# A change to a kernel

A Trainium2 kernel in Tile. Each change is traced through the code before it is run; then its result is given, and at the end why.

## The inputs

From the reference program:

~~~python
D_MODEL = 1024
BATCH = 1
SEQ = 128
DEPTH = 2
DEC_BATCH = 1
DEC_SEQ = 256
PAST_LEN = 128
GRID_W = 64
NA_HEADS = 8
NA_DH = 64
NA_ROWS = 8
NA_COLS = 16
NA_QCOL_BLOCK = 16
NA_KCOL_BLOCK = 32
DIFF_HEADS = 4
DIFF_DH = 64
RET_HEADS = 8
RET_DH = 64
RET_CHUNK = 128
LRU_WIDTH = 512
LRU_BLOCKS = 8
LRU_CONV = 4
LRU_C = 8.0
N_BRANCH = 4
BRANCH_W = 512
D_FF = 4 * D_MODEL
ROPE_BASE = 10000.0
QUERY_BLOCK = 128
EPS = 1e-6
NEG_INF = -1e30
NA_W = NA_HEADS * NA_DH
DIFF_QK_W = 2 * DIFF_HEADS * DIFF_DH
DIFF_V_W = DIFF_HEADS * 2 * DIFF_DH
RET_W = RET_HEADS * RET_DH
IN_WIDTHS = (NA_W, NA_W, NA_W, DIFF_QK_W, DIFF_QK_W, DIFF_V_W, RET_W, RET_W, RET_W, RET_W, LRU_WIDTH, LRU_WIDTH, N_BRANCH * D_MODEL)
IN_WIDTH = sum(IN_WIDTHS)
kernel_name = "hybrid_flow_backbone_ctx_prefix_step"
~~~

The reference program's inputs, by name, type and shape:

~~~text
x_prompt: float32 [1, 128, 1024]
x_sample: float32 [1, 256, 1024]
cache_na_k: float32 [1, 2, 8, 128, 64]
cache_na_v: float32 [1, 2, 8, 128, 64]
cache_diff_k: float32 [1, 2, 2, 4, 128, 64]
cache_diff_v: float32 [1, 2, 4, 128, 128]
state_ret_fwd: float32 [1, 2, 8, 64, 64]
state_ret_bwd: float32 [1, 2, 8, 64, 64]
state_lru_fwd: float32 [1, 2, 512]
state_lru_bwd: float32 [1, 2, 512]
c: float32 [1, 1024]
c_ctx: float32 [1024]
ada_w: float32 [2, 1024, 6144]
ada_b: float32 [2, 6144]
norm_mix_pre: float32 [2, 1024]
norm_mix_post: float32 [2, 1024]
norm_ffn_pre: float32 [2, 1024]
norm_ffn_post: float32 [2, 1024]
w_in: float32 [2, 1024, 10240]
na_rpb: float32 [2, 8, 15, 31]
diff_lq1: float32 [2, 64]
diff_lk1: float32 [2, 64]
diff_lq2: float32 [2, 64]
diff_lk2: float32 [2, 64]
diff_norm: float32 [2, 128]
ret_theta_fwd: float32 [2, 8]
ret_theta_bwd: float32 [2, 8]
ret_norm: float32 [2, 512]
lru_conv_w: float32 [2, 4, 512]
lru_conv_b: float32 [2, 512]
lru_wa_fwd: float32 [2, 8, 64, 64]
lru_ba_fwd: float32 [2, 512]
lru_wx_fwd: float32 [2, 8, 64, 64]
lru_bx_fwd: float32 [2, 512]
lru_lam_fwd: float32 [2, 512]
lru_wa_bwd: float32 [2, 8, 64, 64]
lru_ba_bwd: float32 [2, 512]
lru_wx_bwd: float32 [2, 8, 64, 64]
lru_bx_bwd: float32 [2, 512]
lru_lam_bwd: float32 [2, 512]
w_branch: float32 [2, 4, 512, 1024]
w_out: float32 [2, 1024, 1024]
mlp_w1: float32 [2, 1024, 4096]
mlp_w2: float32 [2, 4096, 1024]
~~~

## The kernel

This version passes the check below. Parts that the changes do not touch are left out, as marked.

~~~python
import math
from contextlib import ExitStack
import numpy as np
import concourse.bass as bass
import concourse.tile as tile
from concourse import mybir
from concourse._compat import with_exitstack
F32 = mybir.dt.float32
F32R = mybir.dt.float32r
AF = mybir.ActivationFunctionType
ALU = mybir.AluOpType
PSUM = bass.MemoryType.PSUM
DRAM = bass.MemoryType.DRAM
DEPTH = 2
D = 1024
KT = D // 128
NTOK = 384
# ... lines 18 to 21 left out
R_MIX, R_FFN, R_CB, R_CW, R_BAF, R_BXF, R_LF, R_BAB, R_BXB, R_LB, R_SF, R_SB, R_RN, R_DN, R_END = (
# ... lines 23 to 49 left out
class Clock:
    HOP = dict(PE=0.1, ACT=0.14, DVE=0.2, POOL=0.06, SP=0.0)
    def __init__(self):
        self.eng = dict(PE=0.0, ACT=0.0, DVE=0.0, POOL=0.0, SP=0.0, Q=0.0, DMA=0.0)
        self.read = {}
        self.ready, self.used, self.slots, self.by, self.free_at, self.parts = {}, {}, {}, {}, {}, {}
    def alloc(self, t, tag, bufs):
        live = self.slots.setdefault(tag, [])
# ... lines 58 to 76 left out
    def at(self, needs):
        return max((x if isinstance(x, float) else self.when(x, "") for x in needs), default=0.0)
# ... lines 79 to 82 left out
    def note(self, eng, cost, outs, ins, dma=0.0):
# ... lines 84 to 93 left out
        self.eng[eng] = e
# ... lines 95 to 114 left out
        self.clock, self.raw, self.key = clock, raw, key
# ... lines 116 to 149 left out
            return n / 600 * (aps[0].shape[0] / 128 if "tile_position" in k else 1)
# ... lines 151 to 157 left out
    for _ in gen:
        pass
@with_exitstack
def hybrid_flow_kernel(ctx: ExitStack, tc: tile.TileContext, I, O):
    nc = tc.nc
    cp = ctx.enter_context(tc.tile_pool(name="cp", bufs=1))
    wp = ctx.enter_context(tc.tile_pool(name="wp", bufs=1))
    sp = ctx.enter_context(tc.tile_pool(name="sp", bufs=1))
    ps = ctx.enter_context(tc.tile_pool(name="ps", bufs=1, space=PSUM))
    dp = ctx.enter_context(tc.tile_pool(name="dp", bufs=1, space=DRAM))
    ctx.enter_context(tc.manual_schedule())
    clock = Clock()
    ACT, DVE, POOL = (Engine(clock, e, k) for e, k in ((nc.scalar, "ACT"), (nc.vector, "DVE"), (nc.gpsimd, "POOL")))
    PE, SP = Engine(clock, nc.tensor, "PE"), Engine(clock, nc.sync, "SP")
    act, dve, pool, mm = ACT.activation, DVE, POOL, PE.matmul
    BUFS = {"raw": 2, "wh": 3, "wl": 3}
    def wtile(shape, dt, tag):
        return clock.alloc(wp.tile(shape, dt, tag=tag, name=tag, bufs=BUFS[tag]), tag, BUFS[tag])
    def stile(shape, tag, bufs, dt=F32):
        return clock.alloc(sp.tile(shape, dt, tag=tag, name=tag, bufs=bufs), tag, bufs)
# ... lines 178 to 181 left out
    def half():
        return stile([128, 512], "half", 6)
    def big():
        return stile([128, 1024], "big", 4)
    def small(n, tag="small", bufs=24):
        return stile([128, n], tag, bufs)
    NB = dict(y=6, mm=2)
    def bank(tag="y"):
        return clock.alloc(ps.tile([128, 512], F32, tag=tag, name=tag, bufs=NB[tag]), tag, NB[tag])
# ... lines 191 to 199 left out
    def load_x_tile(l, t):
        x = big()
        SP.dma_start(x, x_src(l, t))
        return x
    ada0 = []
    for t, tag, n in ((wp, "raw", 2), (wp, "raw", 2), (sp, "hh", 1), (sp, "hl", 1)):
        ada0.append(clock.alloc(t.tile([128, 3072 if t is sp else 2048], F32, tag=tag, name=tag, bufs=n), tag, n))
    ada0 = [b[:, c:c + 1024] for b in ada0 for c in range(0, b.shape[1], 1024)]
    def load_ada0(h, k):
        src = I["ada_w"][0, k * 128:(k + 1) * 128, 0:2048].rearrange("p (c h x) -> p h c x", c=2, h=2)[:, h]
        if h and 4 <= k < 7:
            b = [stile([128, 512], "v", 6) for _ in range(2)]
            for c in range(2):
                SP.dma_start(b[c], src[:, c])
            return b
        if h:
            b = stile([128, 1024], "sbd", 1) if k == 7 else wtile([128, 1024], F32, "wh" if k < 2 else "wl")
        else:
            b = ada0[k]
        SP.dma_start(b.rearrange("p (c x) -> p c x", c=2), src)
        return [b[:, 0:512], b[:, 512:1024]]
    def stage_mix_row(eng, r, l):
        eng.dma_start(r[R_MIX:R_MIX + 8], I["norm_mix_pre"][l].rearrange("(r c) -> r c", c=128))
    ada0_cols = [[load_ada0(0, 0)], []]
    ACT.dma_start(rp[0:8], I["c_ctx"].rearrange("(r c) -> r c", c=128))
    ACT.dma_start(rp[8:16], I["c"].rearrange("o (r c) -> (o r) c", c=128))
    ACT.dma_start(ident, I["const"][:, C_ID:C_ID + 128])
    ada0_cols[0].extend(load_ada0(0, k) for k in range(1, 4))
    X = [load_x_tile(0, 0)]
    ada0_cols[0].extend(load_ada0(0, k) for k in range(4, KT))
    rows0 = big()
    br0, R0 = rows0[:, 0:512], rows0[:, 512:1024]
    dve.memset(rows0, 0.0)
    stage_mix_row(POOL, row0, 0)
    for c in range(2):
        src = I["ada_b"][0, c * 1024:(c + 1) * 1024].rearrange("(h u x) -> u h x", h=2, u=2)
        for q in range(2):
            r = 64 * c + q
            POOL.dma_start(br0[r:r + 33:32].rearrange("u (h x) -> u h x", h=2), src)
    def transpose(out, in_, n=128):
        PE.transpose(out, in_, ident[0:n, 0:n])
    condT = cp.tile([128, KT, 32], F32, name="condT")
    dve.memset(condT, 0.0)
    acc0, pt = bank("mm"), bank("mm")
# ... lines 244 to 246 left out
    dve.tensor_scalar(th, th, 0.5, 0.5, op0=ALU.mult, op1=ALU.add)
    dve.tensor_mul(condT[:, :, 0:2].rearrange("p k q -> p q k"),
                   th.rearrange("p (q k) -> p q k", q=2), pt[:, 0:16].rearrange("p (q k) -> p q k", q=2))
    ones = cp.tile([128, 32], F32, name="ones")
    pool.memset(ones, 1.0)
    mhalf = cp.tile([128, 8], F32, name="mhalf")
    pool.memset(mhalf, -0.5)
    def rstd_(ss, n, width):
        v = small(n)
        dve.tensor_scalar(v, ss, 1.0 / width, EPS, op0=ALU.mult, op1=ALU.add)
# ... lines 257 to 259 left out
    xscr = dp.tile([NTOK, D], F32, name="xscr")
    gscr = {(l, g): dp.tile([2, D], F32, name=f"gscr{l}{g}") for l in range(DEPTH) for g in (1, 2)}
    def stage_rows(l):
        r = rowt[l] = tmp()[0:R_END, 0:128] if l else row0
        for i, (n, row, cnt) in enumerate((("norm_ffn_pre", R_FFN, 8), ("lru_conv_b", R_CB, 4),
# ... lines 265 to 268 left out
            s = I[n]
# ... lines 270 to 274 left out
            (SP if l else POOL).dma_start(r[row:row + cnt], s)
            if i % 2:
                yield
        if l:
            stage_mix_row(SP, r, l)
    rowt = {0: row0}
    def turn_rows(l, p, a=0, b=R_END):
# ... lines 282 to 285 left out
        dve.tensor_scalar(pp[:, a:e], pp[:, a:e], math.sqrt(D), None, op0=ALU.mult)
    def stage_params():
        yield from stage_rows(1)
# ... lines 289 to 291 left out
        for d, n in enumerate(("ret_theta_fwd", "ret_theta_bwd")):
            s = I[n]
            yield
            SP.dma_start(thv[:, :, d], bass.AP(tensor=s.tensor, offset=s.offset, ap=[[0, 128], [8, 2], [1, 8]]))
        dl = half().rearrange("p (i l c) -> p i l c", i=4, l=2)
        for i, n in enumerate(("diff_lq1", "diff_lk1", "diff_lq2", "diff_lk2")):
            s = I[n]
            if i % 2 == 0:
                yield
            SP.dma_start(dl[:, i], bass.AP(tensor=s.tensor, offset=s.offset, ap=[[0, 128], [64, 2], [1, 64]]))
        yield
        yield (rowt[1],)
        turn_rows(1, bank())
        y = scr[:, 48:96]
        ec = scr[:, 96:144]
        pool.memset(ec, math.e)
# ... lines 308 to 310 left out
        for l in range(DEPTH):
            for d, row in enumerate((R_LF, R_LB)):
# ... lines 313 to 322 left out
        dve.tensor_scalar(w, y, 1.0, None, op0=ALU.add)
# ... lines 324 to 329 left out
        dve.tensor_scalar(w, w, -1.0, None, op0=ALU.add)
# ... lines 331 to 336 left out
        dve.tensor_scalar(po, y, -1.0 / 6.0, 0.2, op0=ALU.mult, op1=ALU.add)
        for c in (-0.25, 1.0 / 3.0, -0.5, 1.0):
            dve.tensor_mul(po, po, y)
            dve.tensor_scalar(po, po, c, None, op0=ALU.add)
# ... lines 341 to 350 left out
        for l in range(DEPTH):
            for c in range(2):
                dve.tensor_mul(junk, dl[:, 2 * c, l], dl[:, 2 * c + 1, l])
                dve.tensor_reduce(e2[:, 2 * l + c:2 * l + c + 1], junk, mybir.AxisListType.X, ALU.add)
        pool.tensor_tensor(e2, ec[:, 0:4], e2, op=ALU.pow)
        yield (e2,)
        for l in range(DEPTH):
            pp = pps[l]
            li = 0.8 - 0.6 * math.exp(-0.3 * l)
            nlam = cp.tile([128, 1], F32, name=f"nlam{l}")
            dve.tensor_sub(nlam, e2[:, 2 * l + 1:2 * l + 2], e2[:, 2 * l:2 * l + 1])
            dve.tensor_scalar(nlam, nlam, -li, None, op0=ALU.add)
            hb = cp.tile([128, 24], F32, name=f"hb{l}")
            dve.tensor_scalar(hb, pp[:, R_BAF:R_BAF + 24], 0.5, None, op0=ALU.mult)
            dn = cp.tile([128, 1], F32, name=f"dn{l}")
            dve.tensor_scalar(dn, pp[:, R_DN:R_DN + 1], 1.0 - li, None, op0=ALU.mult)
            rn = cp.tile([128, 4], F32, name=f"rn{l}")
            dve.tensor_scalar(rn, pp[:, R_RN:R_RN + 4], 0.5, None, op0=ALU.mult)
            lg = lp[:, 16 * l:16 * l + 16].rearrange("p (d h) -> p d h", d=2)
            lgc = cp.tile([128, 2, 4], F32, name=f"lgc{l}")
            dve.tensor_copy(lgc[0:64], lg[0:64, :, 0::2])
            dve.tensor_copy(lgc[64:128], lg[64:128, :, 1::2])
            nlb = cp.tile([128, 8], F32, name=f"nlb{l}")
            dve.tensor_scalar(nlb, lg[:, 1], -1.0, None, op0=ALU.mult)
            zt = cp.tile([128, 8, 2], F32, name=f"zt{l}")
            for d, col in enumerate((C_ZF, C_ZB)):
                dve.tensor_scalar(zt[:, :, d], lg[:, d], cst[:, col:col + 1], None, op0=ALU.mult)
            act(zt, zt, AF.Exp)
            LP[l].update(nlam=nlam, hb=hb, dn=dn, rn=rn, lg=lg, nlb=nlb, lgc=lgc, zt=zt,
                         kl=lp[:, 32 + 8 * l:40 + 8 * l].rearrange("p (d j) -> p d j", d=2))
            yield
# ... lines 382 to 393 stand in the diff
            ld["pieces"].append(dict(load=ld, sl=sl, dims=dims, fn=fn, pre=pre, op=None, whole=False, home=None, late=False))
        loads.append(ld)
    def issue_loads(n):
        while state["load"] < min(n, len(loads)):
            i = state["load"]
            if i >= BUFS["raw"] and loads[i - BUFS["raw"]]["left"]:
                break
            ld = loads[i]
            raw = wtile([128, 2048], F32, "raw")
            ld["raw"] = ld["view"](raw)
            SP.dma_start(ld["raw"], ld["src"])
            state["load"] += 1
    def split(hi, lo, s, idle=None):
        t, n = clock.eng, _size(s)
        if t["DVE"] + n / 1920 + n / 960 < t["ACT"] + n / 1200:
            dve.tensor_copy(hi, s)
        else:
            act(hi, s, AF.Copy)
        r = clock.at((hi,))
        if idle is not None and max(t["POOL"], r) + 0.1 + n / 470 + idle < max(t["DVE"], r) + 0.07 + n / 960:
            pool.tensor_tensor(lo, s, hi, op=ALU.subtract)
        else:
            dve.tensor_sub(lo, s, hi)
    def half_of(v, n):
        if isinstance(v, list):
            return v[n]
        return v[:, n] if len(v.shape) == 3 else v[:, n * 512:(n + 1) * 512]
    def home_bia():
# ... lines 422 to 427 stand in the diff
            return [[stile([128, 392], t, n, F32R)[:, 0:256] for _ in range(4)] for t, n in tags]
        return home
    HOMES = [None, home_256((("setA_q", 4), ("setA_k", 4))), home_256((("setB_x", 4), ("setB_g", 4))),
             home_256((("acc", 8), ("acc", 8)))]
    def mark_first(pieces):
        for i, pc in enumerate(pieces):
            pc["home"], pc["late"] = HOMES[i], i > 0
    def ahead(i):
# ... lines 436 to 442 stand in the diff
            p = stream[state["split"]]
            ld = p["load"]
            if ld["raw"] is None:
                issue_loads(state["load"] + 1)
                if ld["raw"] is None:
                    break
            if p["sl"] is not None:
                s = p["sl"](ld["raw"])
                if p["home"]:
                    hi, lo = p["home"]()
                    for n in range(len(hi)):
                        split(hi[n], lo[n], half_of(s, n))
                else:
                    hi = p["dims"](wtile([128, 1024], F32R, "wh"))
                    lo = p["dims"](wtile([128, 1024], F32R, "wl"))
                    split(hi, lo, s, POOL_WHOLE)
                p["op"] = (hi, lo)
                ld["left"] -= 1
            state["split"] += 1
        issue_loads(len(loads))
    def prepare_steps(i, n, when):
        for j in range(i, n):
            pc = stream[j]
            ld = pc["load"]
            if state["split"] < j:
                yield lambda: None if state["split"] < j else 0.0
            issue_loads(len(loads))
            if not pc["home"]:
                yield lambda: None if not when() or state["split"] < j else clock.at((ld["raw"],))
                prepare(j)
                continue
            yield (ld["raw"],)
            hi, lo = pc["home"]()
            for n in range(len(hi)):
                split(hi[n], lo[n], half_of(pc["sl"](ld["raw"]), n), POOL_SMALL)
                yield (ld["raw"],)
            pc["op"] = (hi, lo)
            ld["left"] -= 1
            state["split"] += 1
    def later(gen, tag, cap=(0, 0)):
        task = dict(gen=gen, tag=tag, cap=cap, need=())
        if cap == (0, 0):
            active.append(task)
        else:
            queue.append(task)
    def advance(task):
        r = next(task["gen"], "end")
        if r == "end":
            active.remove(task)
        else:
            task["need"] = r or ()
# ... lines 494 to 513 stand in the diff
            if max(clock.eng["DVE"], clock.eng["ACT"]) > now + BACKLOG or clock.free("y", 6, 2) > now or state["held"] > 4:
                return
            need = task["need"]
            if need() if callable(need) else clock.at(need) <= now:
                advance(task)
    def drain_side(tag):
        while any(t["tag"] == tag for t in queue + active):
            admit()
            for task in list(active):
                if not callable(task["need"]) or task["need"]():
# ... lines 524 to 530 stand in the diff
            if i:
                prepare(ahead(i))
            if p["pre"]:
                p["pre"]()
            poll()
# ... lines 536 to 544 stand in the diff
            for j in range(i, i + n):
                stream[j]["op"] = None
            i += n
    def greedy(gens, rush=()):
        rush = dict(rush)
        def at(g, need):
            t = need() if callable(need) else clock.at(need)
            return math.inf if t is None else max(t - rush.get(g, 0.0), now)
        todo = [[g, next(g)] for g in gens]
        while todo:
            now = min(clock.eng["ACT"], clock.eng["DVE"])
            c = min(todo, key=lambda c: at(*c))
            r = next(c[0], "end")
            if r == "end":
                todo.remove(c)
            else:
                c[1] = r
    def tail_products(f, ops, done):
        for t in range(3):
# ... lines 564 to 566 left out
            for s, n in order:
                f(s, t, n, *ops[s])
                yield (clock.eng["PE"],)
                if s == 3:
                    done.append((t, n))
    def products(i, order, rd, f):
        for s, h in order:
            def need():
                if len(rd) <= h or stream[i + s]["op"] is None:
                    return None
                hi, lo = stream[i + s]["op"]
                return max(rd[h], clock.eng["PE"], clock.at((lo[-1] if isinstance(lo, list) else lo,)))
            yield need
            f(s, *stream[i + s]["op"])
    def hl_tiles():
        t = (stile([128, KT, NTOK], "hh", 1, F32R), stile([128, KT, NTOK], "hl", 1, F32R))
        clock.parts.update((x.name, KT) for x in t)
# ... lines 584 to 586 left out
    def square(v, s):
        if v.space == PSUM or clock.eng["ACT"] < clock.eng["DVE"]:
            act(stile([128, 512], "vctx", 1), v, AF.Square, accum_out=s)
        else:
            dve.scalar_tensor_tensor(stile([128, 512], "kctx", 1), v, 1.0, v, op0=ALU.mult, op1=ALU.mult, accum_out=s)
    def rstd_row(ss):
        v, r = small(1), small(1)
        dve.tensor_scalar(v, ss[:, 0:1], ss[:, 1:2], D * EPS, op0=ALU.add, op1=ALU.add)
        pool.tensor_tensor(r, v, mhalf[:, 0:1], op=ALU.pow)
        return r
    def post_norm(x, t, y, G, done):
# ... lines 598 to 600 left out
        for n in range(2):
            yield lambda n=n: clock.at((y[n],)) if (t, n) in done else None
            square(y[n], ss[:, n:n + 1])
            d.append(half())
# ... lines 605 to 610 left out
        for n in range(2):
            xs = halves(x)[n]
            dve.scalar_tensor_tensor(xs, d[n], r, xs, op0=ALU.mult, op1=ALU.add)
    def pre_norm_a(x, tag, out, banks=None):
# ... lines 615 to 621 left out
        xn = [half() for _ in range(2)]
        dve.tensor_scalar(xn[0], x[:, 0:512], r, None, op0=ALU.mult)
        act(xn[1], x[:, 512:1024], AF.Copy, scale=r)
        for n in range(2):
            yield (xn[n],)
            out.append(banks[n] if banks else bank(tag))
            for j in range(4):
                transpose(out[n][:, j * 128:(j + 1) * 128], xn[n][:, j * 128:(j + 1) * 128])
    def pre_norm_b(t, H, AB, ps_, rd):
# ... lines 631 to 633 left out
        for n in range(2):
            p = ps_[n]
            yield lambda n=n, p=p: clock.at((p, AB[n][0])) if n < len(AB) else None
            A, B = AB[n]
            hf = half()
            on_act = clock.eng["ACT"] < clock.eng["DVE"]
            for j in range(4):
                k = n * 4 + j
                s = slice(j * 128, (j + 1) * 128)
                if on_act:
                    act(hf[:, s], p[:, s], AF.Identity, scale=A[:, k, q:q + 1], bias=B[:, k, q:q + 1])
                else:
                    dve.tensor_scalar(hf[:, s], p[:, s], A[:, k, q:q + 1], B[:, k, q:q + 1], op0=ALU.mult, op1=ALU.add)
            hv = hf.rearrange("p (j c) -> p j c", j=4)
            yield (hf,)
            split(hh[:, n * 4:n * 4 + 4, dst], hl[:, n * 4:n * 4 + 4, dst], hv)
            rd.append(clock.at((hl,)))
    def pre_norm(x, t, H, AB, tag, rd):
# ... lines 652 to 713 stand in the diff
            dve.scalar_tensor_tensor(A[:, :, q], sc[:, :, q], 1.0, pp[:, row:row + 8], op0=ALU.add, op1=ALU.mult)
        return A
    def gain_tiles(l, g):
        G = []
        for q in range(2):
            G.append([stile([128, 512], "v", 6) for _ in range(2)])
            for n in range(2):
                s = gscr[l, g][q:q + 1, n * 512:(n + 1) * 512]
                SP.dma_start(G[q][n], s.to_broadcast([128, 512]))
        return G
    def triple(p, pairs):
        n = len(pairs)
        for i, (ah, al, bh, bl) in enumerate(pairs):
            mm(p, ah, bh, start=i == 0, stop=False)
            mm(p, ah, bl, start=False, stop=False)
            mm(p, al, bh, start=False, stop=i == n - 1)
            if i % 2:
                yield
    def add_proj_cm(l, c0, n, H, evac, pre=None):
        def piece(i):
            def fn(hi, lo):
                p = bank("mm")[:, 0:NTOK]
                hh, hl = H()
                yield from triple(p, [(hi[:, k], lo[:, k], hh[:, k], hl[:, k]) for k in range(KT)])
                evac(i, p)
            return fn
        for i in range(0, n, 2):
            src = I["w_in"][l][:, c0 + i * 128:c0 + i * 128 + 256].rearrange("(k p) c -> p k c", p=128)
            add_load(src, lambda raw: raw.rearrange("p (k c) -> p k c", k=KT),
                     [((lambda v, s=s: v[:, :, s * 128:(s + 1) * 128]),
                       (lambda t: t.rearrange("p (k c) -> p k c", k=KT)),
                       piece(i + s), pre if i + s == 0 else None) for s in range(2)])
    def add_proj_tm(l, c0, H, evac, first=False):
        st = {}
        def part(i, t, hi, lo):
            hh, hl = H()
            if i == 0:
                st[t] = bank()
                state["held"] += 1
            tk = slice(t * 128, (t + 1) * 128)
            p = st[t][:, (i % 2) * 256:(i % 2) * 256 + 256] if first else st[t]
            n, k0 = (4, (i // 2) * 4) if first else (2, i * 2)
            for kk in range(n):
                k = k0 + kk
                wh, wl = half_of(hi, kk), half_of(lo, kk)
                mm(p, hh[:, k, tk], wh, start=i + kk == 0, stop=False)
                mm(p, hl[:, k, tk], wh, start=False, stop=False)
                mm(p, hh[:, k, tk], wl, start=False, stop=i == 3 and kk == n - 1)
            if i == 3:
                evac(t, st[t])
                state["held"] -= 1
        def piece(kq):
            def fn(hi, lo):
                for t in range(3):
                    part(kq, t, hi, lo)
                    yield
            return fn
        for khalf in range(2):
            src = I["w_in"][l][khalf * 512:(khalf + 1) * 512, c0:c0 + 512].rearrange("(k p) c -> p k c", p=128)
# ... lines 773 to 778 left out
            add_load(src, lambda raw: raw.rearrange("p (k c) -> p k c", k=4),
                     [(*cut[s], piece(khalf * 2 + s), None) for s in range(2)])
        if first:
            mark_first(loads[-2]["pieces"] + loads[-1]["pieces"])
        return lambda i, t, rd: products(i, ((0, 0), (1, 0), (2, 1), (3, 1)), rd, lambda s, hi, lo: part(s, t, hi, lo))
    def add_layer(l):
        S = {}
        P = lambda k: LP[l][k]
        def vtile():
            return stile([128, 512], "v", 6)
        def heads(v, n):
            return v.rearrange("p (h d) -> p h d", h=n)
        def v_evac(name, out=None, n=8):
            S[name] = [None] * 3
            def ev(t, p):
# ... lines 794 to 796 left out
                if t == 0 and out is not None:
                    ACT.dma_start(out.rearrange("h t d -> t h d"), heads(v, n))
            return ev
        def load_ctx(kname, vname, comps):
            kr = half()
            if comps:
                POOL.dma_start(kr.rearrange("p (c h d) -> p c h d", c=2, h=4)[:, 0], I[kname][0, l, 0].rearrange("h t d -> t h d"))
                POOL.dma_start(kr.rearrange("p (c h d) -> p c h d", c=2, h=4)[:, 1], I[kname][0, l, 1].rearrange("h t d -> t h d"))
                vh = 4
            else:
                POOL.dma_start(heads(kr, 8), I[kname][0, l].rearrange("h t d -> t h d"))
                vh = 8
            vc = stile([128, 512], "vctx", 1)
            POOL.dma_start(heads(vc, vh), I[vname][0, l].rearrange("h t d -> t h d"))
            return kr, vc
        def ctx_task(key, kname, vname, comps):
            kr, vc = load_ctx(kname, vname, comps)
            yield (kr,)
            p = bank()
            for j in range(4):
                transpose(p[:, j * 128:(j + 1) * 128], kr[:, j * 128:(j + 1) * 128])
            kc = stile([128, 512], "kctx", 1).rearrange("p (j c) -> p j c", j=4)
            act(kc, p.rearrange("p (j c) -> p j c", j=4), AF.Copy)
            S[key] = kc, vc
        def key_out(tiles, outs):
            yield tiles
            p = bank()
            for j in range(4):
                transpose(p[:, j * 128:(j + 1) * 128], tiles[j][:, 0:128])
            ko = half()
            act(ko, p, AF.Copy)
            n = 8 // len(outs)
            for i, o in enumerate(outs):
# ... lines 830 to 842 left out
        def rope(x):
            p = bank()[:, 0:256]
# ... lines 845 to 853 left out
        def dq_evac(i, p):
# ... lines 855 to 857 left out
            if i == 0:
                lru_load()
                later(ctx_task("dctx", "cache_diff_k", "cache_diff_v", True), "yB")
            later(rope_task(t), "yB")
        def dk_evac(i, p):
# ... lines 863 to 865 left out
            later(rope_task(t), "yB")
            if i == 3:
                later(key_out(S["dk"], [O["df_k"][0, l, c].rearrange("h t d -> t h d") for c in range(2)]), "yB")
                for h in range(4):
                    later(diff_head(h), "yB", (4, 1))
                later(S["split_yB"](), "yB")
        def diff_head(h):
            pr, rb = h // 2, 64 * (h % 2)
            js = (pr, 2 + pr)
# ... lines 875 to 877 left out
            at = big()
            atv = at[:, 0:768].rearrange("p (b t c) -> p b t c", b=3, t=2)
            def combine(er):
# ... lines 881 to 886 left out
                dve.scalar_tensor_tensor(e0, e1, r1l, e0, op0=ALU.mult, op1=ALU.add)
                return e0
            def sample(t):
                er = []
                for c in range(2):
                    s = bank()[:, 0:384]
# ... lines 893 to 958 left out
            return stile([128, 392], "acc", 8)
# ... lines 960 to 1000 left out
        def lru_tile(j):
# ... lines 1002 to 1038 left out
            for d in range(2):
# ... lines 1040 to 1042 left out
                st = P("pp")[:, (R_SF, R_SB)[d] + j:(R_SF, R_SB)[d] + j + 1]
# ... lines 1044 to 1067 left out
        def rg_evac(j, p):
# ... lines 1069 to 1074 left out
            if j == 0:
                S["sbd"] = stile([128, 1024], "sbd", 1)
                pool.memset(S["sbd"], 0.0)
                sbd = S["sbd"].rearrange("p (d j c) -> p d j c", d=2, j=4)
# ... lines 1079 to 1095 left out
        def ret_pair(j):
# ... lines 1097 to 1138 left out
            sbd = S["sbd"].rearrange("p (d j c) -> p d j c", d=2, j=4)
# ... lines 1140 to 1285 left out
        acc, th = {}, {}
# ... lines 1287 to 1294 left out
        def add_gate_branch(bi, ykey, first, last):
# ... lines 1296 to 1308 left out
            def need_y():
                drain_side(ykey)
                if last:
                    drain_side("ada")
# ... lines 1313 to 1315 left out
            def piece(dd):
                def fn(hi, lo):
                    for s in range(2):
                        d = 2 * dd + s
                        p = bank("mm")[:, 0:NTOK]
                        c = slice(s * 128, (s + 1) * 128)
                        yield from triple(p, [(hi[:, k, c], lo[:, k, c], Y["h"][k], Y["l"][k]) for k in range(4)])
                        if first:
                            acc[d] = atile()[:, 0:NTOK]
                            dve.scalar_tensor_tensor(acc[d], th[d], 1.0, p, op0=ALU.add, op1=ALU.mult)
                        else:
                            t = th[d]
                            dve.scalar_tensor_tensor(t, t, 1.0, p, op0=ALU.add, op1=ALU.mult)
                            (dve if last else pool).tensor_tensor(acc[d], acc[d], t, op=ALU.add)
                    if dd == 3:
                        S["yfree"] = True
                    if last and dd == 2:
                        S["M"] = hl_tiles()
                    if last and dd >= 2:
                        for d in range(4) if dd == 2 else range(4, 8):
                            split_m(d)
                return fn
            for dq in range(2):
                add_proj_cm(l, 6144 + bi * 1024 + dq * 512, 4, H, lambda i, p, dq=dq: gate_evac(dq * 4 + i, p))
                src = I["w_branch"][l, bi][:, dq * 512:(dq + 1) * 512].rearrange("(k p) c -> p k c", p=128)
# ... lines 1341 to 1345 left out
        def out_mm(k, t, hi, lo, banks=(0, 1)):
# ... lines 1347 to 1353 left out
        def add_out():
            def piece(k):
                def fn(hi, lo):
                    if k == 0:
                        S["y"] = [[bank() for _ in range(2)] for _ in range(3)]
                    for t in range(3):
                        out_mm(k, t, hi, lo)
                        yield
                return fn
            for k in range(0, KT, 2):
                src = I["w_out"][l][k * 128:(k + 2) * 128].rearrange("(k p) c -> p k c", p=128)
                add_load(src, lambda raw: raw.rearrange("p (k c) -> p k c", k=2),
                         [((lambda v, s=s: v[:, s]), (lambda t: t), piece(k + s), None)
                          for s in range(2)])
            tail = loads[-2]["pieces"][0]
            tail["home"], loads[-2]["pieces"][1]["home"] = home_bia, home_sbd
            tail["whole"], tail["fn"] = True, out_tail
        def out_tail(i):
            prepare(i + 4)
            ops = [stream[i + s]["op"] for s in range(4)]
# ... lines 1374 to 1376 left out
            def rows_(t):
                yield from post_norm(S["X"][t], t, S["y"][t], S["G"], done)
                yield from pre_norm(S["X"][t], t, S["H2"], (S["A2"], S["B2"]), "y", rd[t])
            def ups(t):
# ... lines 1381 to 1383 left out
                def part(s, hi, lo):
                    if not p:
                        p.append(bank("mm"))
                    c = slice((s // 2) * 256, (s // 2) * 256 + 256)
                    for kk in range(4):
                        k = (s % 2) * 4 + kk
                        wh, wl = half_of(hi, kk), half_of(lo, kk)
                        mm(p[0][:, c], hh[:, k, tk], wh, start=s + kk == 0, stop=False)
                        mm(p[0][:, c], hl[:, k, tk], wh, start=False, stop=False)
                        mm(p[0][:, c], hh[:, k, tk], wl, start=False, stop=s == 3 and kk == 3)
                yield from products(i + 4, ((0, 0), (2, 0), (1, 1), (3, 1)), rd[t], part)
                p = p[0]
                yield (p,)
                r = half()
                act(r, p, AF.Relu)
                dve.tensor_mul(r, r, p)
                if t == 2:
                    later(turn(t, r, "mm"), "turn")
                else:
                    yield from turn(t, r, "y")
            def turn(t, r, tag):
                yield (r,)
                p = bank(tag)
# ... lines 1407 to 1409 left out
                if t < 2:
                    sh, sl = (stile([128, 640], "bia", 4, F32R)[:, 0:512] for _ in range(2))
                else:
                    b = stile([128, 1024], "sbd", 1, F32R)
                    sh, sl = b[:, 0:512], b[:, 512:1024]
                act(sh, p, AF.Copy)
                dve.tensor_sub(sl, p, sh)
                for f in range(4):
                    s_[f, t] = (sh[:, f * 128:(f + 1) * 128], sl[:, f * 128:(f + 1) * 128])
            tail = tail_products(lambda s, t, n, hi, lo: out_mm(KT - 4 + s, t, hi, lo, (n,)), ops, done)
# ... lines 1420 to 1422 left out
            S["z"] = [[bank() for _ in range(2)] for _ in range(3)]
            return 8
        s_ = {}
        def up_mm(p, tk, hi, lo):
            hh, hl = S["H2"]
            yield from triple(p[:, tk], [(hi[:, k], lo[:, k], hh[:, k, tk], hl[:, k, tk]) for k in range(KT)])
        def up_evac(f, p):
# ... lines 1430 to 1433 left out
            sh = stile([128, NTOK], "yh", 4, F32R)
            sl = stile([128, NTOK], "yl", 4, F32R)
            act(sh, r, AF.Copy)
            dve.tensor_sub(sl, r, sh)
            for t in range(3):
                s_[f, t] = (sh[:, t * 128:(t + 1) * 128], sl[:, t * 128:(t + 1) * 128])
        def down_mm(f, t, hi, lo, banks=(0, 1)):
            sh, sl = s_[f, t]
            for n in banks:
                p, wh, wl = S["z"][t][n], half_of(hi, n), half_of(lo, n)
                mm(p, sh, wh, start=f == 0, stop=False)
                mm(p, sl, wh, start=False, stop=False)
                mm(p, sh, wl, start=False, stop=f == 31)
        def add_mlp():
            def up(f):
                def fn(hi, lo):
                    p = bank("mm")
                    yield from up_mm(p, slice(0, NTOK), hi, lo)
                    up_evac(f, p)
                return fn
            def down(f):
                def fn(hi, lo):
                    for t in range(3):
                        down_mm(f, t, hi, lo)
                        yield
                return fn
            def w1(f):
                src = I["mlp_w1"][l][:, f * 128:f * 128 + 256].rearrange("(k p) c -> p k c", p=128)
                add_load(src, lambda raw: raw.rearrange("p (k c) -> p k c", k=KT),
                         [((lambda v, s=s: v[:, :, s * 128:(s + 1) * 128]),
                           (lambda t: t.rearrange("p (k c) -> p k c", k=KT)), up(f + s), None) for s in range(2)])
            def w2(f, pre=None):
                src = I["mlp_w2"][l][f * 128:f * 128 + 256].rearrange("(k p) c -> p k c", p=128)
                add_load(src, lambda raw: raw.rearrange("p (k c) -> p k c", k=2),
                         [((lambda v, s=s: v[:, s]), (lambda t: t), down(f + s), None if s else pre) for s in range(2)])
            n = len(loads)
            for f in (0, 2):
                w1(f)
            mark_first(loads[n]["pieces"] + loads[n + 1]["pieces"])
            for ld in loads[n:]:
                for s, pc in enumerate(ld["pieces"]):
                    pc["sl"] = lambda v, s=s: v[:, 4 * s:4 * s + 4]
                    pc["dims"] = lambda t: t.rearrange("p (k c) -> p k c", k=4)
            w1(4)
            w2(0, lambda: drain_side("turn"))
# ... lines 1479 to 1485 left out
            tail = loads[-2]["pieces"][0]
            tail["home"], loads[-2]["pieces"][1]["home"] = home_bia, home_sbd
            tail["whole"], tail["fn"] = True, mlp_tail
        def mlp_tail(i):
            drain_side("ada")
            prepare(i + 4)
            ops = [stream[i + s]["op"] for s in range(4) if i + s < len(stream)]
            done = []
            tail = tail_products(lambda s, t, n, hi, lo: down_mm(28 + s, t, hi, lo, (n,)), ops, done)
            nxt = layers[l + 1] if l + 1 < DEPTH else None
            if nxt is None:
                def out(t):
                    yield from post_norm(S["X"][t], t, S["z"][t], S["G2"], done)
                    dst = O["y_p"][0] if t == 0 else O["y_s"][0, (t - 1) * 128:t * 128]
                    SP.dma_start(dst, S["X"][t])
                greedy([tail] + [out(t) for t in range(3)])
                return 4
            H = nxt["S"]["H"] = hl_tiles()
            nxt["S"]["hst"] = stile([128, 8], "hst", 2)
            A, B = mix_cols(l + 1)
            rd = [[], [], []]
            def rows_(t):
                yield from post_norm(S["X"][t], t, S["z"][t], S["G2"], done)
                SP.dma_start(xscr[t * 128:(t + 1) * 128], S["X"][t])
                yield from pre_norm(S["X"][t], t, H, (A, B), "mm", rd[t])
# ... lines 1511 to 1522 left out
        add_proj_cm(l, col(9), 4, H, rg_evac)
        add_proj_tm(l, col(8), H, v_evac("rv"))
        add_gate_branch(1, "yB", True, False)
        add_proj_cm(l, col(6), 4, H, rq_evac)
        add_proj_cm(l, col(7), 4, H, rk_evac)
        add_gate_branch(3, "yD", False, False)
        add_proj_tm(l, col(2), H, v_evac("nv", O["na_v"][0, l], 8))
        add_proj_cm(l, col(0), 4, H, nq_evac)
        add_proj_cm(l, col(1), 4, H, nk_evac)
        add_gate_branch(2, "yC", False, False)
        add_gate_branch(0, "yA", False, True)
        add_out()
        n_mixer = len(loads)
        add_mlp()
        return dict(S=S, first=first, n_mixer=n_mixer)
    MOD = {}
    layers = []
    pps = [cp.tile([128, R_END], F32, name=f"pp{l}") for l in range(DEPTH)]
# ... lines 1541 to 1569 stand in the diff
    S0 = layers[0]["S"]
    S0["hst"] = stile([128, 8], "hst", 2)
    def mod_product(h, k):
        hs = slice(h * 256, (h + 1) * 256)
        for c in range(2):
            for u in range(2):
                g = 32 * (2 * c + u)
                mm(acc0[g:g + 32, hs], condT[:, k], ada0_cols[h][k][c][:, u * 256:(u + 1) * 256],
                   start=k == 0, stop=k == KT - 1, tile_position=(0, g))
    def modulation(h, k0):
        hs = slice(h * 256, (h + 1) * 256)
        for k in range(k0, KT):
            t = clock.at(ada0_cols[h][k])
            yield lambda: 0.0 if clock.eng["PE"] > t else t
            mod_product(h, k)
        yield (clock.at((acc0,)),)
        dve.tensor_add(R0[:, hs], acc0[:, hs], br0[:, hs])
        yield (clock.at((R0,)),)
# ... lines 1588 to 1590 left out
        yield (clock.at((pt,)),)
# ... lines 1592 to 1594 left out
        for q in range(2):
            dve.scalar_tensor_tensor(A0[:, 4 * h:4 * h + 4, q], mod0[:, 2 + h, :, q], 1.0,
                                     pps[0][:, R_MIX + 4 * h:R_MIX + 4 * h + 4], op0=ALU.add, op1=ALU.mult)
        if h == 0:
            S0["H"] = hl_tiles()
        AB.append((A0, mod0[:, 0:2].rearrange("p g j q -> p (g j) q")))
    def start(i):
# ... lines 1602 to 1604 left out
        issue_loads(1)
        X.extend([load_x_tile(0, 1)])
        ada0_cols[1].extend(load_ada0(1, k) for k in range(2))
        X.extend([load_x_tile(0, 2)])
        ada0_cols[1].extend(load_ada0(1, k) for k in range(2, KT))
        issue_loads(2)
        SP.dma_start(cst, I["const"][:, 0:C_END])
        rd, turned = [[], [], []], [[], [], []]
        first = layers[0]["first"]
        banks = [bank() for _ in range(6)]
        def rows_(t):
            yield from pre_norm_a(X[t], None, turned[t], banks[t::3])
            yield lambda: 0.0 if AB else None
            yield from pre_norm_b(t, S0["H"], AB, turned[t], rd[t])
        def down(t):
            yield lambda: 0.0 if AB else None
            yield from first(i, t, rd[t])
# ... lines 1622 to 1627 left out
        later(stage_params(), "yB")
        return 4
    p0 = loads[0]["pieces"][0]
    p0["whole"], p0["fn"] = True, start
    run_stream()
    drain_side("out")
_INS = ['x_prompt', 'x_sample', 'cache_na_k', 'cache_na_v', 'cache_diff_k', 'cache_diff_v', 'state_ret_fwd',
        'state_ret_bwd', 'state_lru_fwd', 'state_lru_bwd', 'c', 'c_ctx', 'ada_w', 'ada_b', 'norm_mix_pre',
        'norm_mix_post', 'norm_ffn_pre', 'norm_ffn_post', 'w_in', 'na_rpb', 'diff_lq1', 'diff_lk1', 'diff_lq2',
# ... lines 1637 to 1644 left out
def kernel(**inputs):
    import concourse.bacc as _bacc
    from concourse.bass_utils import run_bass_kernel_spmd as _run
# ... lines 1648 to 1658 left out
    return tuple(np.asarray(r.results[0][f"out_{name}"]) for name, _ in _OUTS)
~~~

## The check

Each version is built for the chip and then run in the instruction-level simulator with its race detector on. The run must end, and the outputs must be finite and agree with the reference within bounds. A version can fail by a data race, a semaphore race, a deadlock, NaN or inf, wrong values, a read of memory that it has not written, or a refusal by the build. The simulator fills memory that was never written with NaN and refuses most reads of bytes that still belong to an earlier tile. Tile gives a tile its slot at its first write; tiles of one tag take their slots in the order in which the code first writes them, while other ready work may be reordered; a deadlock over slots is found when the kernel is built.

## Change 1, to the kernel above

~~~diff
--- before.py
+++ after.py
@@ -382,12 +382,12 @@
     loads = []
     state = dict(load=0, split=0, held=0)
     LA = 2
-    queue, active, stream, whole_loads = [], [], [], []
+    queue, active, stream = [], [], []
     LIMIT = (8, 2)
     POOL_SMALL, POOL_WHOLE = 0.5, 1.75
     RUSH = (0.3, 0.0, 0.0)
     BACKLOG = 2.25
-    WHOLE_AHEAD = 0.25
+    ADA_LOADS = 3
     def add_load(src, view, pieces):
         ld = dict(src=src, view=view, pieces=[], raw=None, left=len(pieces))
         for sl, dims, fn, pre in pieces:
@@ -422,6 +422,7 @@
         b = [stile([128, 640], "bia", 4, F32R)[:, 0:512] for _ in range(4)]
         return b[0:2], b[2:4]
     def home_sbd():
+        drain_side("ada")
         return [[b[:, 0:512], b[:, 512:1024]] for b in (stile([128, 1024], "sbd", 1, F32R), stile([128, 1024], "big", 4, F32R))]
     def home_256(tags):
         def home():
@@ -436,7 +437,7 @@
         n = LA
         while i + 1 < len(stream) and not stream[i + 1]["late"] and (n or stream[i + 1]["home"]):
             i += 1
-            n -= stream[i]["home"] is None and stream[i]["sl"] is not None
+            n -= stream[i]["home"] is None
         return i
     def prepare(i):
         while state["split"] <= min(i, len(stream) - 1):
@@ -494,20 +495,7 @@
     def admit():
         while queue and all(sum(t["cap"][i] for t in active) + queue[0]["cap"][i] <= LIMIT[i] for i in range(2)):
             active.append(queue.pop(0))
-    def unsplit():
-        p = whole_loads[0]
-        if p["op"] is None:
-            p["op"] = p["fn"](p["load"]["raw"])
-        if next(p["op"], "end") == "end":
-            p["load"]["left"] -= 1
-            whole_loads.pop(0)
-            issue_loads(len(loads))
     def poll():
-        while whole_loads:
-            raw = whole_loads[0]["load"]["raw"]
-            if raw is None or max(clock.at((raw,)), clock.eng["DVE"]) > clock.eng["PE"] + WHOLE_AHEAD:
-                break
-            unsplit()
         admit()
         for task in list(active):
             now = clock.eng["PE"]
@@ -524,7 +512,6 @@
                     advance(task)
     def run_stream():
         stream.extend(p for ld in loads for p in ld["pieces"])
-        whole_loads.extend(p for p in stream if p["sl"] is None)
         i = 0
         while i < len(stream):
             p = stream[i]
@@ -536,9 +523,6 @@
             n = 1
             if p["whole"]:
                 n = p["fn"](i)
-            elif p["sl"] is None:
-                while whole_loads and whole_loads[0] is p:
-                    unsplit()
             else:
                 for _ in p["fn"](*p["op"]):
                     poll()
@@ -652,62 +636,66 @@
         out = []
         yield from pre_norm_a(x, tag, out)
         yield from pre_norm_b(t, H, (AB, AB), out, rd)
-    def add_ada(l, part, tags, ps_tag):
-        g = {2: 1, 5: 2}.get(part)
-        st = {}
-        def finish():
-            acc = st["acc"]
-            br, pr = half(), half() if g else None
-            dve.memset(br, 0.0)
-            if g:
-                dve.memset(pr, 1.0)
+    def ada(parts, tags, ps_tag):
+        todo = [(*at, k, u) for at in parts for k in range(KT) for u in range(2)]
+        there = []
+        def load():
+            if todo:
+                l, n, k, u = todo.pop(0)
+                b = half()
+                c = n * 1024 + u * 512
+                SP.dma_start(b, I["ada_w"][l, k * 128:(k + 1) * 128, c:c + 512])
+                there.append(b)
+        for _ in range(ADA_LOADS):
+            load()
+        for l, n in parts:
+            acc = [stile([128, 1024], *t) for t in tags]
+            for k in range(KT):
+                for u in range(2):
+                    raw = there.pop(0)
+                    yield (raw,)
+                    for q in range(2):
+                        a, c = acc[q][:, u * 512:(u + 1) * 512], condT[:, k, q:q + 1]
+                        if k == 0:
+                            dve.tensor_scalar(a, raw, c, None, op0=ALU.mult)
+                        else:
+                            dve.scalar_tensor_tensor(a, raw, c, a, op0=ALU.mult, op1=ALU.add)
+                    load()
+            yield from ada_end(l, n, acc, ps_tag)
+    def ada_end(l, n, acc, ps_tag):
+        g = {2: 1, 5: 2}.get(n)
+        br = half()
+        dve.memset(br, 0.0)
+        for q in range(2):
+            POOL.dma_start(br[32 * q::64], I["ada_b"][l, n * 1024:n * 1024 + 1024].rearrange("(u c) -> u c", u=2))
+        if g:
+            pr = half()
+            dve.memset(pr, 1.0)
+            gain = I["norm_mix_post" if g == 1 else "norm_ffn_post"][l].rearrange("(u c) -> u c", u=2)
             for q in range(2):
-                POOL.dma_start(br[32 * q::64], I["ada_b"][l, part * 1024:part * 1024 + 1024].rearrange("(u c) -> u c", u=2))
-                if g:
-                    gain = I["norm_mix_post" if g == 1 else "norm_ffn_post"][l].rearrange("(u c) -> u c", u=2)
-                    POOL.dma_start(pr[32 * q::64], gain)
-            yield (*acc, br)
-            p = bank(ps_tag)
-            for u in range(2):
-                for q in range(2):
-                    r = 64 * u + 32 * q
-                    mm(p[r:r + 32], ones, acc[q][:, u * 512:(u + 1) * 512], start=True, stop=True, tile_position=(0, r))
-            R = half()
-            dve.tensor_add(R, p, br)
-            if g:
-                dve.scalar_tensor_tensor(R, R, math.sqrt(D), pr, op0=ALU.mult, op1=ALU.mult)
-                for q in range(2):
-                    SP.dma_start(gscr[l, g][q].rearrange("(u c) -> u c", u=2), R[32 * q::64])
-                if g == 2:
-                    layers[l]["S"]["G2"] = gain_tiles(l, 2)
-                return
-            yield (R,)
-            p = bank(ps_tag)
-            for j in range(4):
-                transpose(p[:, j * 128:(j + 1) * 128], R[:, j * 128:(j + 1) * 128])
-            mod = MOD[l, part] = stile([128, KT, 2], "mod", 6)
-            for u in range(2):
-                dve.tensor_copy(mod[:, 4 * u:4 * u + 4], p.rearrange("p (j g) -> p j g", j=4)[:, :, 64 * u:64 * u + 33:32])
-        def piece(i):
-            def fn(raw):
-                if i == 0:
-                    drain_side("ada")
-                    st["acc"] = [stile([128, 1024], *t) for t in tags]
-                for kk in range(2):
-                    k = 2 * i + kk
-                    for q in range(2):
-                        acc, c = st["acc"][q], condT[:, k, q:q + 1]
-                        if k == 0:
-                            dve.tensor_scalar(acc, raw[:, kk], c, None, op0=ALU.mult)
-                        else:
-                            dve.scalar_tensor_tensor(acc, raw[:, kk], c, acc, op0=ALU.mult, op1=ALU.add)
-                        yield
-                if i == 3:
-                    later(finish(), "ada")
-            return fn
-        for i in range(KT // 2):
-            src = I["ada_w"][l, i * 256:(i + 1) * 256, part * 1024:(part + 1) * 1024].rearrange("(k p) c -> p k c", p=128)
-            add_load(src, lambda raw: raw.rearrange("p (k c) -> p k c", k=2), [(None, None, piece(i), None)])
+                POOL.dma_start(pr[32 * q::64], gain)
+        yield (*acc, br)
+        p = bank(ps_tag)
+        for u in range(2):
+            for q in range(2):
+                r = 64 * u + 32 * q
+                mm(p[r:r + 32], ones, acc[q][:, u * 512:(u + 1) * 512], start=True, stop=True, tile_position=(0, r))
+        dve.tensor_add(br, p, br)
+        if g:
+            dve.scalar_tensor_tensor(br, br, math.sqrt(D), pr, op0=ALU.mult, op1=ALU.mult)
+            for q in range(2):
+                SP.dma_start(gscr[l, g][q].rearrange("(u c) -> u c", u=2), br[32 * q::64])
+            if g == 2:
+                layers[l]["S"]["G2"] = gain_tiles(l, 2)
+            return
+        yield (br,)
+        p = bank(ps_tag)
+        for j in range(4):
+            transpose(p[:, j * 128:(j + 1) * 128], br[:, j * 128:(j + 1) * 128])
+        yield (p,)
+        mod = MOD[l, n] = stile([128, KT, 2], "mod", 6)
+        for u in range(2):
+            dve.tensor_copy(mod[:, 4 * u:4 * u + 4], p.rearrange("p (j g) -> p j g", j=4)[:, :, 64 * u:64 * u + 33:32])
     def scale_cols(sc, pp, row):
         A = stile([128, KT, 2], "A", 2)
         for q in range(2):
@@ -1541,29 +1529,20 @@
     LP = [dict(pp=pp) for pp in pps]
     def mix_cols(l):
         return scale_cols(MOD[l, 1], pps[l], R_MIX), MOD[l, 0]
-    def take(f, *a):
+    PLAN = (([(0, 2), (0, 3), (0, 4)], 12, [(0, 5), (1, 0), (1, 1), (1, 3)]), ([(1, 2), (1, 4)], 12, [(1, 5)]))
+    def begin(i, parts, tags, ps_tag):
+        pc = loads[i]["pieces"][0]
+        pre = pc["pre"]
+        def fn():
+            if pre:
+                pre()
+            later(ada(parts, tags, ps_tag), "ada")
+        pc["pre"] = fn
+    for l, (mix, at, mlp) in enumerate(PLAN):
         n = len(loads)
-        r = f(*a)
-        out = loads[n:]
-        del loads[n:]
-        return r, out
-    def spread(body, ad, lo, hi):
-        n = len(ad)
-        out = []
-        for i, ld in enumerate(body):
-            out.append(ld)
-            while i >= lo and ad and (n - len(ad)) * (hi - lo) <= (i - lo) * n:
-                out.append(ad.pop(0))
-        assert not ad
-        return out
-    BIG2, BIG_SBD = (("big", 4), ("big", 4)), (("big", 4), ("sbd", 1))
-    for l in range(DEPTH):
-        ad = [ld for part in (2, 3, 4) for ld in take(add_ada, l, part, BIG2, "y")[1]]
-        ad2 = [ld for ll, part in ((l, 5), (l + 1, 0), (l + 1, 1)) if ll < DEPTH for ld in take(add_ada, ll, part, BIG_SBD, "mm")[1]]
-        lay, body = take(add_layer, l)
-        n = lay["n_mixer"] - len(loads)
-        layers.append(lay)
-        loads.extend(spread(body[:n], ad, 2, n - 8) + spread(body[n:], ad2, 7, len(body) - n - 6))
+        layers.append(add_layer(l))
+        begin(n + at, mix, (("big", 4), ("big", 4)), "y")
+        begin(layers[l]["n_mixer"] + 7, mlp, (("big", 4), ("sbd", 1)), "mm")
     mod0 = stile([128, 4, 4, 2], "mod0", 1)
     A0 = stile([128, KT, 2], "A", 2)
     AB = []
~~~

### Trace

1. Hunks in order.
   - State: `whole_loads` and `WHOLE_AHEAD` go, `ADA_LOADS = 3` comes.
   - `home_sbd` gains `drain_side("ada")`. `ahead` drops the `sl is not None` term.
   - `unsplit`, its loop in `poll`, and its uses in `run_stream` go.
   - `add_ada` (weights through tag `raw`) becomes `ada`/`ada_end`. Weights now go through tag `half` (6 slots of [128,512]), accumulators stay on `big`/`sbd`, banks stay `y` or `mm`, `R` is folded into `br`, and one `yield (p,)` is added.
   - `take`/`spread` become `PLAN` and `begin`, which hook a `pre` at loads n+12 and n_mixer+7.

2. Leftovers of the removed path. Does any piece still carry `sl` None? The only producer was `add_load(..., [(None, None, piece(i), None)])`, now gone. The remaining `if p["sl"] is not None` in `prepare` is always true for the printed producers, so each load's `left` reaches 0 by splitting and `raw` rotates. The new `n -= stream[i]["home"] is None` therefore counts as before. Closed.

3. Indices of `ada`. `todo` holds `(l, n, k, u)` with u innermost: 16 entries per part. The first three `load()` calls fetch (k0,u0), (k0,u1), (k1,u0). The loop pops in the same k,u order, and at each trip `load()` appends one. Middle trip k=4,u=0: `there` holds (4,0), (4,1), (5,0). Last trip of part 1, k=7,u=1: the pop leaves two entries, and `load()` adds the next part's (0,1+1 -> k=1,u=0), leaving its first three. On the last part `todo` is empty, so `there` drains to 0 exactly at k=7,u=1.
   Columns are `n*1024 + u*512`, at most 5*1024+512+512 = 6144, which is six parts. Each accumulator half is written at k==0 by `tensor_scalar` before any `scalar_tensor_tensor` reads it. All operands are SBUF and start at partition 0. Both halves are complete before `ada_end` reads 1024 columns. Closed.

4. `ada_end` operands. `br` is zeroed, then rows 0,64 (q=0) and 32,96 (q=1) are filled by POOL DMA. The four matmuls write p[0:32], p[32:64], p[64:96] and p[96:128], all 512 columns, so `dve.tensor_add(br, p, br)` reads 128 written rows. It has one PSUM input and one SBUF input, which VectorE allows; the output equals the input element by element. Each matmul has `start=True` in its own quadrant. The Trainium skill's PSUM page says a first matmul clears bits only over the quadrants it writes, so none disturbs another. Is in-place unsafe? Input and output coincide fully, and a two-input fp32 op has no two-port mode. Closed.

5. The gain path. With `g`, `pr` is all ones plus four gain rows, `br` is scaled, and rows 32q::64 go by SP to `gscr`. `gain_tiles` reads `gscr` back in DRAM, a Tile tile, so the dependency is tracked. For g==2 `layers[l]["S"]["G2"]` is set at run time, after `layers.append`. Closed.

6. Who produces each modulation before use?
   - Layer 0: parts 2,3,4 in the mixer. `need_y` with `last` calls `drain_side("ada")` before the out stage.
   - MLP of layer 0: parts (0,5), (1,0), (1,1), (1,3). `mlp_tail` drains before `mix_cols(1)` and before `S["G2"]`.
   - Layer 1: (1,2), (1,4) in the mixer, (1,5) in the MLP. (1,3) comes from the previous MLP.

   All of (0,2..5) and (1,0..5) are covered; (0,0) and (0,1) come from `mod0`. Tag `mod` has 6 slots and gets (0,3), (0,4), (1,0), (1,1), (1,3), (1,4): exactly 6, with no wrap. Closed.

7. Placement. `n` is taken before `add_layer`, so n+12 is load 12 of the layer, and `n_mixer` is an absolute length, so n_mixer+7 is absolute too. `start` consumes 4 pieces. `out_tail` returns 8, which are the last 2 loads of the mixer and the first 2 of the MLP, so load 7 of the MLP is not skipped. A `pre` already there is saved and called first. `later` with cap (0,0) makes the task active at once. Closed.

8. Tag `sbd`, one slot. `turn` for t==2 writes sh,sl into it and `down_mm` reads them for f 0..3. Could the ada accumulator be first written before `w2(2)` is emitted? Known order: w1(0), w1(2), w1(4), w2(0) are loads 0..3; the rest of the order is left out. If w1 and w2 alternate, w2(2) is load 5, before 7. The removed code let its part in after load 7, one load later. The printed lines show no contradiction.
   At the end, `home_sbd` takes the slot for weights during look-ahead. Without a drain the task would still hold it with unissued reads, but the new `drain_side("ada")` emits them all first. Closed.

9. Is that drain re-entrant? `home_sbd` is reached from `prepare`, called in `run_stream` before the piece generator starts, or from a tail function. No ada generator calls `prepare`, so none is already executing. For the out tail, `need_y` has already drained ada before the six `y` banks are taken, so the drain is empty there and asks for no seventh bank. Closed.

10. Tag `big`, four slots. In the mixer: 2 accumulators plus diff heads with cap (4,1) under LIMIT (8,2), hence at most two `at` tiles: 4. In the MLP: 3 X tiles plus one accumulator: 4. The tail's `big` weights follow the drain: 4 again. The peaks match the slots. Closed for the printed users.

11. Tag `mm`, two slots, with the new `yield (p,)` after the transposes. One `up` piece holds one bank and ada one. The next `up` starts after the previous bank's evacuation has been emitted, so a free slot exists. Only one ada task is active and it never holds two live banks: the first p is read by `tensor_add` before the second is allocated. In `drain_side` the copy follows at once. Closed.

12. Tag `half`, six slots, the real growth. Inside `ada_end` with a further part pending: 3 prefetched, `br`, `pr`, that is 5 live across `yield (*acc, br)`. The removed code held at most 3 (`br`, `pr`, `R`). Can two more live halves exist then? `kr` of `ctx_task` would be the sixth and fits. `ko` of `key_out` has its read issued with its write. `dl` in `stage_params` is long-lived; that task is active from `start`, long before load 12, and is drained with `yB`. The `combine` lines and the bodies of NA, retention and LRU are left out, so their halves cannot be counted. In the norm tails, which hold several halves, ada has been drained. No printed line forces a seventh live half, though this margin is the thinnest of the change.

13. Order of SP DMAs into `half`. `load()` comes after the reads of the raw tile popped in that trip, so a slot's release is always already emitted, and a blocked SP queue waits only on earlier-emitted work. The DMA write waits for those VectorE readers through Tile's release. Closed.

14. Weighing. Values, coverage, bank use and the `sbd`/`big` handover all close. The riskiest new access is the prefetched weights in `half` beside `br` and `pr`: five of six slots, closed only for printed users; a seventh live half could show as a deadlock at build. Second is the `sbd` handover, closed by `drain_side("ada")` in `home_sbd`. The forecast is that the version passes, with a slot deadlock as the main residual risk.

Verdict before the run: it passes the check (chance of passing: 77 in 100).

### Result

The version passed the check.

## Why change 1 passed

A near version deadlocked:

~~~text
DeadlockException: Deadlock detected!
Tile sbd_7986 (needed by I-7988, InstActivation from kernel.py::119) is waiting for a slot of tag 'sbd' (without tag= or offset=, a tile's tag is its name) of pool 'sp' (bufs=1); all of that tag's slots are held by sbd_7571.
Tile raw_7994 (needed by I-7995, InstDMACopy from kernel.py::119) is waiting for a slot of tag 'raw' (without tag= or offset=, a tile's tag is its name) of pool 'wp' (bufs=2); all of that tag's slots are held by raw_7910, raw_7992.
[cut]
~~~

From that version to this one:

~~~diff
--- before.py
+++ after.py
@@ -423,4 +423,5 @@
         return b[0:2], b[2:4]
     def home_sbd():
+        drain_side("ada")
         return [[b[:, 0:512], b[:, 512:1024]] for b in (stile([128, 1024], "sbd", 1, F32R), stile([128, 1024], "big", 4, F32R))]
     def home_256(tags):
~~~

The weak point is the single slot of tag `sbd`. In the MLP, `ada` takes its second accumulator from `("sbd", 1)`. `ada_end` reads it last, in the matmuls on `acc[q]`. The tail's weights need the same slot through `home_sbd`.

`mlp_tail` does begin with `drain_side("ada")`, but that can come too late. `run_stream` calls `prepare(ahead(i))` before the stage runs, and `ahead` goes on past its count while the next piece has a `home`. So `home_sbd` can run while the side task still owes its reads.

With `drain_side("ada")` as its first line, every remaining accumulator read is emitted before `stile([128, 1024], "sbd", 1, F32R)` is written.

The near version differs only by that line. Its build stopped with `sbd_7986`, needed by the activation I-7988, waiting for the slot held by `sbd_7571`. Likely the first is the split weight tile and the second the accumulator; the message does not name their roles. The `raw` wait, with `raw_7910` and `raw_7992` holding both slots, is likely a consequence, because their splits stand behind the blocked one.

The message and the check's text say that a tile needs a free slot at its first write; under `tc.manual_schedule()`, which fixes each engine's order, the build deadlocks when the reads that would free the slot stand behind that write or behind work that waits for it. The near version gave no program, so nothing reached a chip.

The trace in hindsight. The forecast was right. Steps 8 and 9 decided it: they name the one-slot `sbd` handover during look-ahead, and close it with the drain in `home_sbd`. Step 13 is too broad: the first `ADA_LOADS` calls of `load()` run before any tile has been popped, so their slots must come free from other users of `half`, which the step does not show. The 16 loads per part, six `mod` tiles and five `half` tiles (three prefetched, `br`, `pr`) all hold.

Step 8 guessed the order of w1 and w2 from left-out lines. Steps 10 and 12 counted only printed users of `big` and `half`; in step 12, that `dl` is gone by load 12 was not shown. The pass settles that neither tag deadlocks in the build. It settles nothing about a chip run, which is not run. Step 14 ranked `half` above `sbd`, but the near run shows `sbd` was the slot that needed the new line.

To carry over. When a side task holds a one-slot tag that look-ahead also writes, check that its last reads are emitted before the look-ahead allocation, since a drain at the start of the later stage can come too late.
